# A change to a kernel

A Trainium2 kernel in raw Bass. Each change is traced through the code before it is run; then its result is given, and at the end why.

## The inputs

From the reference program:

~~~python
D_MODEL = 1024
BATCH = 1
SEQ = 512
DEPTH = 2
CTX_LEN = 256
GRID_W = 64
N_MIXERS = 4
N_GQA = (DEPTH + 3) // N_MIXERS
N_S5 = (DEPTH + 2) // N_MIXERS
N_SSD = (DEPTH + 1) // N_MIXERS
N_NA = DEPTH // N_MIXERS
N_MOD = 6
D_FF = 4 * D_MODEL
NORM_EPS = 1e-6
GQA_HEAD_DIM = 128
GQA_HEADS = D_MODEL // GQA_HEAD_DIM
GQA_KV_HEADS = 2
GQA_GROUP = GQA_HEADS // GQA_KV_HEADS
Q_BLOCK = 128
ROPE_THETA = 10000.0
S5_GROUP = 16
S5_GROUPS = D_MODEL // S5_GROUP
S5_STATE = 64
S5_DT_MIN = 0.001
S5_DT_MAX = 0.1
SSD_D_INNER = 2 * D_MODEL
SSD_HEAD_DIM = 64
SSD_HEADS = SSD_D_INNER // SSD_HEAD_DIM
SSD_GROUPS = 4
SSD_STATE = 128
SSD_CONV = 5
SSD_CHUNK = 128
SSD_CONV_CH = SSD_D_INNER + 2 * SSD_GROUPS * SSD_STATE
SSD_IN = SSD_D_INNER + SSD_CONV_CH + 2 * SSD_HEADS
SSD_DT_MIN = 0.001
SSD_DT_MAX = 0.1
NA_HEAD_DIM = 64
NA_HEADS = D_MODEL // NA_HEAD_DIM
NA_WIN_ROWS = 8
NA_WIN_COLS = 16
kernel_name = "hybrid_interleaved_flow_trunk"
~~~

The reference program's inputs, by name, type and shape:

~~~text
x: float32 [1, 512, 1024]
c: float32 [1, 1024]
ctx: float32 [1, 256, 1024]
c_ctx: float32 [1024]
ada_w: float32 [2, 1024, 6144]
ada_b: float32 [2, 6144]
norm_g: float32 [2, 4, 1024]
mlp_w1: float32 [2, 1024, 4096]
mlp_w2: float32 [2, 4096, 1024]
gqa_w_qkv: float32 [1, 1024, 1536]
gqa_q_norm: float32 [1, 128]
gqa_k_norm: float32 [1, 128]
gqa_w_o: float32 [1, 1024, 1024]
s5_a_re: float32 [1, 2, 64, 64]
s5_a_im: float32 [1, 2, 64, 64]
s5_log_dt: float32 [1, 2, 64]
s5_b_re: float32 [1, 2, 64, 64, 16]
s5_b_im: float32 [1, 2, 64, 64, 16]
s5_c_re: float32 [1, 2, 64, 16, 64]
s5_c_im: float32 [1, 2, 64, 16, 64]
s5_d: float32 [1, 1024]
s5_glu_w: float32 [1, 1024, 1024]
s5_glu_b: float32 [1, 1024]
ssd_w_in: float32 [0, 1024, 5184]
ssd_conv_w: float32 [0, 5, 3072]
ssd_conv_b: float32 [0, 3072]
ssd_dt_bias: float32 [0, 2, 32]
ssd_a_log: float32 [0, 2, 32]
ssd_d: float32 [0, 32]
ssd_norm_g: float32 [0, 2048]
ssd_w_out: float32 [0, 2048, 1024]
na_w_qkv: float32 [0, 1024, 3072]
na_rpb: float32 [0, 16, 15, 31]
na_w_o: float32 [0, 1024, 1024]
~~~

## The kernel

This version passes the check below. Parts that the changes do not touch are left out, as marked.

~~~python
import math
from contextlib import ExitStack
import numpy as np
import concourse.bass as bass
from concourse import mybir
F32 = mybir.dt.float32
F32R = mybir.dt.float32r
ACT = mybir.ActivationFunctionType
ALU = mybir.AluOpType
AX = mybir.AxisListType
P = 128
D = 1024
KT = D // P
SEQ, CTX = 512, 256
T = CTX + SEQ
CH = 8
NCC, NCL = CTX // CH, SEQ // CH
NCH = NCC + NCL
FF = 4 * D
EPS = 1e-6
HD = 128
HEADS, KVH = 8, 2
GROUPS, SC = 64, 16
NP = 64
# ... lines 25 to 30 left out
C3 = 8192
PI_LO = TWO_PI - PI_HI - PI_MID
def build(nc, a, out):
    ctx = ExitStack()
    with ctx:
        sems = {}
        def sem(name):
            if name not in sems:
                sems[name] = ctx.enter_context(nc.semaphore(name))
            return sems[name]
        def sb(stack, name, shape, dt=F32):
            return stack.enter_context(nc.sbuf_tensor(name, shape, dt))
        ps = ctx.enter_context(nc.psum_tensor("ps", [P, 8, 512], F32))
        xT = sb(ctx, "xT", [P, KT, T])
        sq = sb(ctx, "sq", [P, 2, T])
        tmp = sb(ctx, "tmp", [P, 2, T])
        rst = sb(ctx, "rst", [P, T])
        consts = sb(ctx, "squares_rot", [P, 3 * P])
        ident, ones, rotm = consts[:, 0:P], consts[:, P:2 * P], consts[:, 2 * P:3 * P]
# ... lines 50 to 55 left out
        mod = sb(ctx, "mod", [P, 2, 6, KT, 2])
        coef = sb(ctx, "coef", [P, 2, 4, KT, 2])
# ... lines 58 to 61 left out
        A = ExitStack()
        sil = sb(A, "sil", [P, KT, 32])
        raw = sb(A, "raw", [P, NRAW, UNIT])
        h_hi = sb(A, "h_hi", [P, KT, T], F32R)
        h_lo = sb(A, "h_lo", [P, KT, T], F32R)
# ... lines 67 to 80 left out
        with ExitStack() as s:
            ytok = sb(s, "ytok", [P, 8, CH, P])
            pv = sb(s, "pv", [P, 2 * GROUPS * SC + SC])
            qv = sb(s, "qv", [P, 2 * GROUPS, SC])
            powT = sb(s, "powT", [P, 2, 9, P])
            a8 = sb(s, "a8", [P, 2, 2, 2, 32])
            S = sb(s, "S", [P, 97 * P])
            with ExitStack() as s1:
                U = sb(s1, "U", [P, GROUPS, NCH])
                pw = sb(s1, "pw", [P, 2 * GROUPS, SC])
                qw = sb(s1, "qw", [P, 2 * GROUPS, SC])
                wp = sb(s1, "wp", [P, 8, P])
                wT = sb(s1, "wT", [P, 8, P])
                ml = sb(s1, "ml", [P, 8, CH, SC])
                sdm = sb(s1, "sdm", [P, 16, SC])
            with ExitStack() as s1:
                sst = sb(s1, "sst", [P, 2, GROUPS, NCL])
                xv = sb(s1, "xv", [P, 2, 2, 8, P])
        flat_tok = ytok[:, :, :, :].rearrange("p b t n -> p (b t n)")
# ... lines 100 to 106 stand in the diff
            return [(True, v[:, :, n0 + 256 * i:n0 + 256 * (i + 1)]) for i in range(n)]
        def ada_units(l, j0, j1):
            v = a["ada_w"][l].rearrange("(k p) n -> p k n", p=P)
            return [(False, v[:, :, 256 * i:256 * (i + 1)]) for i in range(4 * j0, 4 * j1)]
# ... lines 111 to 126 left out
        NG = FF // 256
# ... lines 128 to 141 left out
        G_GLU = G_MLP0 + 10 * NG + 24
# ... lines 143 to 186 left out
        SEG0 = [(0, CTX, 1), (CTX, SEQ, 0)]
# ... lines 188 to 213 left out
        def power(r, b, d, inward):
            g0 = d * GROUPS + 8 * b
            lo = 0 if inward else 1
# ... lines 217 to 239 left out
        def bc_src(lo, is_b, c):
            if is_b:
                v = S[:, 2048:2048 + 3072].rearrange("p (r s c) -> p r s c", r=3, s=NP)
                return v[:, lo:lo + 2, :, c].rearrange("p r s -> p (r s)")
            return S[:, C3 + 192 * c + NP * lo:C3 + 192 * c + NP * lo + P]
# ... lines 245 to 248 left out
            return q_rms[:, c:c + 1]
        def wide_units(u):
            return sum(nk == 6 for _, _, nk in att[:u])
        def tile64(i):
# ... lines 253 to 258 stand in the diff
            src = Sv[64 * g2:64 * g2 + 64, NCC:NCH, d, r, :]
            if d == 1:
                src = src[:, ::-1, :]
            dst = sst[64 * r:64 * r + 64, d, :, :].rearrange("p (q g) n -> p n q g", g=2)[:, :, :, g2]
            copy(dst, src).then_inc(sem("restacked" if eng is nc.vector else "restacked_act"), 1)
        block = ctx.enter_context(nc.Block())
        @block.sync
        def _(sp):
            def x_rows(t, is_ctx):
                src = a["ctx" if is_ctx else "x"][0].rearrange("(j t) n -> t j n", t=CH)[t]
                nch = NCC if is_ctx else NCL
                per = P // nch
                tile = t // per + (0 if is_ctx else 2)
                return tile, xtok[nch * (t % per):nch * (t % per + 1), tile, :], src
            def load(n, src, k):
                sp.dma_start(slot_view(n, k), src).then_inc(sem(f"raw_landed{n % NRAW}"), 16)
            def free_ada(u):
                if u % 2 == 0:
                    sp.wait_ge(sem("ada_used"), u // 2 + 1)
                elif u < 8:
                    sp.wait_ge(sem("rows_ready"), u // 2 + 1)
                else:
                    sp.wait_ge(sem("acc_ready"), seq.index(("rows", u // 2)) + 1)
            kinds = [s for s, _ in first]
            for is_ctx in (True, False):
                for t in range(CH):
                    tile, dst, src = x_rows(t, is_ctx)
                    sp.dma_start(dst, src).then_inc(sem(f"x_landed{tile}"), 16)
            for n, (is_split, src) in enumerate(first):
                if n >= NRAW:
                    o = n - NRAW
                    if kinds[o]:
                        sp.wait_ge(sem("w_split"), sum(kinds[:o]) + 1)
# ... lines 292 to 294 left out
            def free_split(m, i=0):
                sp.wait_ge(sem("w_split"), m + 1 + i)
            free_split(M_MLP0 - 4)
            load(N_MLP0, w1v[0][0], 8)
            base = N_MLP0 + 1
            m = M_MLP0 + 1
            def mlp0_slot_free(c, i, loop):
                if not loop and i == 0 and c < 4:
                    sp.wait_ge(sem("w_split"), M_MLP0 - 3 + c + 1)
                elif c % 4 == 1:
                    sp.wait_ge(sem("ada_used"), 2 * i + 12 + c // 4)
                elif c % 4 == 3:
                    if loop:
                        sp.wait_ge(sem("acc_ready"), 24 * (i - 1) + g_rows(1 + c // 4) + 1)
                    else:
                        sp.wait_ge(sem("acc_ready"), g_rows(c // 4 - 1) + 1)
                else:
                    sp.wait_ge(sem("w_split"), 4 * i + m + (c - 4) // 2 + 1)
# ... lines 313 to 329 left out
            for c, (src, k) in enumerate(tail):
                if c < 4:
                    if c == 1:
                        sp.wait_ge(sem("ada_used"), 24)
                    elif c == 3:
                        sp.wait_ge(sem("acc_ready"), g_rows(ADA_STEPS - 1) + 1)
                    else:
                        sp.wait_ge(sem("w_split"), mm - 2 + c // 2 + 1)
                else:
# ... lines 339 to 345 stand in the diff
            for r, name in enumerate(("s5_c_re", "s5_c_im")):
                sp.dma_start(S[:, 6144 + 1024 * r:6144 + 1024 * (r + 1)],
                             a[name][0].rearrange("d g c p -> (d g) (c p)")).then_inc(sem("s5_in"), 16)
            for r, name in enumerate(("s5_a_re", "s5_a_im")):
                sp.dma_start((are, aim)[r],
                             a[name][0].rearrange("d g p -> (d g) p")).then_inc(sem("s5_in"), 16)
            sp.wait_ge(sem("d_zero"), 1)
            with nc.allow_non_contiguous_dma(reason="1 KiB and 4 KiB of parameters"):
                sp.dma_start(dtl, a["s5_log_dt"][0].rearrange("d (g o) -> (d g) o", o=1)) \
                    .then_inc(sem("s5_in"), 16)
                dsrc = a["s5_d"][0].rearrange("(b s c) -> s c b", s=4, c=SC)
                for s in range(4):
                    sp.dma_start(dcol[32 * s:32 * s + SC, :], dsrc[s]).then_inc(sem("d_in"), 16)
            sp.wait_ge(sem("yT_ready"), KT)
# ... lines 360 to 373 left out
            for r in range(4):
                sp.wait_ge(sem("o_act"), r + 1)
                sp.wait_ge(sem("o_dve"), r + 1)
                for t in (2 * r, 2 * r + 1):
                    sp.dma_start(ov[t], xtok[64 * (t % 2):64 * (t % 2) + 64, r, :]).then_inc(sem("stored"), 16)
            sp.wait_ge(sem("stored"), 16 * CH)
        @block.gpsimd
        def _(pool):
            nc.gpsimd.memset(epsc[:, :], EPS).then_inc(sem("eps_set"), 1)
            def zero_y(n):
                pool.wait_ge(sem("x_added"), n)
                nc.gpsimd.memset(ybuf[:, :, :], 0.0).then_inc(sem("y_zero"), 1)
# ... lines 386 to 391 stand in the diff
                for d in range(2):
                    i = 2 * b + d
                    if i >= 1:
                        pool.wait_ge(sem("wp_sum"), i)
                    nc.gpsimd.tensor_tensor(mul_buf(tmp), per_t(qw, b, d), power(1, b, d, True), ALU.mult) \
                        .then_inc(sem("m2_ready"), 1)
            pvv = pv[:, 0:2 * GROUPS * SC].rearrange("p (g c) -> p g c", c=SC)
            pool.wait_ge(sem("wp_sum"), 16)
            pool.wait_ge(sem("bu_ready"), 16)
            pool.wait_ge(sem("h1_ready"), KT)
# ... lines 402 to 424 left out
        def _(pe):
# ... lines 426 to 436 left out
            def tile(m, j, g, k_tiles, moving, chunks, gi=0, wi=0, static=True):
# ... lines 438 to 445 left out
                q.then_inc(sem("acc_ready"), 1)
# ... lines 447 to 470 left out
            nc.tensor.transpose(ps[:, 6, 128:224], rows[0:96, 1, :], ident[0:96, 0:96]).then_inc(sem("cols_ready"), 1)
# ... lines 472 to 496 left out
            def h_tile_after(base):
                def f(k):
                    pe.wait_ge(sem("h_split"), base + k + 1)
# ... lines 500 to 503 left out
            for g, (kind, i) in enumerate(seq):
                if kind == "head":
                    tile(i // 2, i % 2, g, KT, h_tile if i else h_tile_after(0), L0)
                elif kind == "turn":
# ... lines 508 to 513 left out
                    mm(ps[:, b, :], rotm, qk[:, i, CTX:T], start=True, stop=True).then_inc(sem("acc_ready"), 1)
                elif kind == "squares":
# ... lines 516 to 519 left out
                    q.then_inc(sem("acc_ready"), 1)
                elif kind == "rows":
                    open_group(g)
                    n = unit_of_ada(2 * i)
                    ada_rows(2 * (g % 4), i, (n, n + 1)).then_inc(sem("acc_ready"), 1)
                elif kind == "cols":
                    pe.wait_ge(sem("acc_taken"), seq.index(("rows", i)) + 1)
                    open_group(g)
                    ada_cols(ps[:, 2 * (g % 4), 0:8], row_buf(i)).then_inc(sem("acc_ready"), 1)
                else:
# ... lines 530 to 534 left out
                    q.then_inc(sem("acc_ready"), 1)
# ... lines 536 to 580 left out
            def mlp(l, m0, n0, h_base, chunks):
# ... lines 582 to 591 left out
                def double(i, with_ada, static=False):
                    s0, m1 = (12, m0 + 25) if static else (0, m0 + 1)
                    for st in range(2):
                        hidden(m1 + 2 * st, s0 + st + 1, i, static)
                        if with_ada:
# ... lines 597 to 599 left out
                            ada_rows(2 * (g % 4), None, (n, n + 2), 32 * i).then_inc(sem("acc_ready"), 1)
# ... lines 601 to 604 left out
                            ada_cols(ps[:, 2 * (g % 4), 0:8], rst[:, 0:512]).then_inc(sem("acc_ready"), 1)
# ... lines 606 to 611 left out
                double(0, False, True)
                hidden(m0 + 29, 15)
                output(m0 + 30, 14)
                output(m0 + 31, 15)
# ... lines 616 to 656 stand in the diff
                if j >= 1:
                    pe.wait_ge(sem("wT_taken"), j)
                for g in range(8):
                    q = nc.tensor.transpose(ps[:, g // 4, P * (g % 4):P * (g % 4) + P], wp[:, g, :], ident)
# ... lines 661 to 663 left out
                for g in range(8):
                    g0 = SC * (GROUPS * d + 8 * b + g)
                    c0 = 256 * d + P * (g // 4)
                    q = mm(kernel_bank(b)[32 * (g % 4):32 * (g % 4) + 32, c0:c0 + P], pv[:, g0:g0 + 32], wp[:, g, :],
# ... lines 668 to 742 left out
            pe.wait_ge(sem("x_added"), 4 * KT)
# ... lines 744 to 750 left out
        def _(act):
            A_ = nc.scalar.activation
            act.dma_start(consts[:, :], a["consts"][:, 0:3 * P]).then_inc(sem("const_in"), 16)
            act.dma_start(cmask[:, :], a["consts"][:, 3 * P:3 * P + SC]).then_inc(sem("const_in"), 16)
            act.dma_start(rope[:, 0:2 * SEQ], a["consts"][:, 3 * P + SC:]).then_inc(sem("rope_in"), 16)
# ... lines 756 to 763 left out
            def split_hi(m, n, gi=0, ni=0):
                act.wait_ge(sem(f"raw_landed{n % NRAW}"), 16 * (n // NRAW + 1) + ni)
                if m >= 2:
                    act.wait_ge(sem("acc_ready"), groups_after(m - 2) + gi)
                A_(w_hi[:, m % 2, :], raw[:, n % NRAW, :], ACT.Copy).then_inc(sem("w_hi_done"), 1)
            def norm_rstd(n, src_ready):
                ch = norm_chunks(n)
                w = sum(c[1] for c in ch)
                for k in range(KT):
                    src_ready(k)
                    if k >= 2:
                        act.wait_ge(sem("sq_used"), KT * n + k - 1)
                    A_(sq[:, k % 2, 0:w], norm_src(n, k), ACT.Square).then_inc(sem("sq_ready"), 1)
                act.wait_ge(sem("sq_used"), KT * (n + 1))
                A_(by_chunk(rst[:, 0:w], ch), banks(0, ch), ACT.Ln, bias=epsc[:, :], scale=1.0 / D) \
# ... lines 779 to 788 stand in the diff
                    act.wait_ge(sem("sil_zero"), 1)
                    A_(sil[:, :, 0:2], cols[:, 0:16].rearrange("p (v k) -> p k v", v=2), ACT.Silu) \
                        .then_inc(sem("sil_ready"), 1)
                act.wait_ge(sem("xT_ready"), 2 * r + 1)
                A_(xT[:, 0:4, P * r:P * r + P], ps[:, (2 * r) % 6, :].rearrange("p (k t) -> p k t", k=4), ACT.Copy) \
                    .then_inc(sem("xT_act"), 1)
            act.wait_ge(sem("eps_set"), 1)
            def x_there(k):
                if k == 0:
                    act.wait_ge(sem("xT_act"), 6)
# ... lines 799 to 805 stand in the diff
                if hd >= 2:
                    act.wait_ge(sem("acc_ready"), seq.index(("turn", hd - 2)) + 1)
                A_(by_chunk(sq[:, hd % 2, :], L0), ring(seq.index(("head", hd)), L0), ACT.Square, scale=HD ** -0.5) \
                    .then_inc(sem("hsq_ready"), 1)
# ... lines 810 to 814 left out
            act.wait_ge(sem("acc_taken"), seq.index(("turn", HEADS - 1)) + 1)
            A_(q_rms[:, :], q_rms[:, :], ACT.Ln, bias=epsc[:, :]).then_inc(sem("hln_done"), 1)
            for hd in (HEADS, HEADS + 1):
                act.wait_ge(sem("acc_taken"), seq.index(("squares", hd)) + 1)
                A_(key_rms(hd), tmp[:, hd % 2, :], ACT.Ln, bias=epsc[:, :]).then_inc(sem("hln_done"), 1)
            act.wait_ge(sem("hln_done"), 3)
            for hd in (HEADS, HEADS + 1):
                A_(key_rms(hd), key_rms(hd), ACT.Exp, scale=-0.5).then_inc(sem("k_rstd"), 1)
            A_(q_rms[:, :], q_rms[:, :], ACT.Exp, scale=-0.5).then_inc(sem("q_rstd"), 1)
            act.wait_ge(sem("q_rstd"), 1)
            split_hi(6, unit_of_split(6))
            def softmax_exp(t):
# ... lines 827 to 831 left out
                A_(by_chunk(sq[:, t % 2, 0:P * nk], ch), banks(2 * (t % 2), ch), ACT.Exp,
                   bias=nmax[:, t % 2:t % 2 + 1], scale=q_scale(t), accum_out=rsum[:, t % 2:t % 2 + 1]).then_inc(sem("exp_done"), 1)
            softmax_exp(0)
            softmax_exp(1)
            for u, (hd, q0, nk) in enumerate(att):
# ... lines 837 to 846 left out
                A_(h_hi[:, hd, q0:q0 + 256], ps[:, 7, 0:256], ACT.Copy) \
# ... lines 848 to 855 left out
            def x_updated(base):
                def f(k):
                    act.wait_ge(sem("x_added"), base + k + 1)
# ... lines 859 to 865 stand in the diff
                def hidden(group, i=0):
                    for j in range(2):
                        g = g_hidden(l, group, j)
                        act.wait_ge(sem("acc_ready"), g + 1 + dg * i)
                        if group >= 1:
                            act.wait_ge(sem("acc_taken"), g_hidden(l, group - 1, j) + 1 + dg * i)
                        A_(by_chunk(sq[:, j, 0:w], chunks), ring(g, chunks), ACT.Relu).then_inc(sem("relu_done"), 1)
                        act.wait_ge(sem("acc_taken"), g + 1 + dg * i)
                        if group >= 2:
                            act.wait_ge(sem("acc_ready"), g_out(l, group - 2, KT - 1) + 1 + dg * i)
                        A_(a_hi[:, 2 * (group % 2) + j, 0:w], tmp[:, j, 0:w], ACT.Copy).then_inc(sem("a_hi_done"), 1)
# ... lines 877 to 897 left out
                    n = n0 + 29
                split_hi(m0 + 30, n + 1)
                hidden(15)
# ... lines 901 to 907 stand in the diff
            A_(mag, lr, ACT.Exp).then_inc(sem("mag_ready"), 1)
# ... lines 909 to 916 stand in the diff
                    act.wait_ge(sem("bu_ready"), j)
                A_(wT[:, :, :], ps[:, 0:2, :].rearrange("p a (b n) -> p (a b) n", n=P), ACT.Copy) \
                    .then_inc(sem("wT_taken"), 1)
            matrices_out(0)
            for j in range(16):
# ... lines 922 to 924 left out
                if d:
# ... lines 926 to 930 left out
                    A_(kernels(b)[:, :, P:15 * SC], kp[:, 1, :, SC:P], ACT.Copy).then_inc(sem("kf_copied"), 1)
                act.wait_ge(sem("bu_ready"), j + 1)
                for r in range(2):
                    src = ps[:, 3 + r, 0:4 * NCH].rearrange("p (q n) -> p n q", n=NCH)
# ... lines 935 to 941 left out
            for b in range(8):
                for h in range(4):
# ... lines 944 to 946 left out
                    src = ps[:, h, :].rearrange("p (t g c) -> p t g c", t=4, g=4)[:, :, :, 0:SC]
                    dst = ml[:, 4 * (h // 2):4 * (h // 2) + 4, 4 * (h % 2):4 * (h % 2) + 4, :] \
                        .rearrange("p g t c -> p t g c")
                    A_(dst, src, ACT.Copy).then_inc(sem("ml_taken"), 1)
# ... lines 951 to 957 left out
            for k in range(KT):
                act.wait_ge(sem("yT_ready"), k + 1)
                A_(ybuf[:, k, 0:SEQ], ps[:, 4 + k % 4, :], ACT.Gelu_apprx_tanh).then_inc(sem("g_ready"), 1)
                act.wait_ge(sem("g_ready"), k + 1)
                A_(h_hi[:, k, 0:SEQ], ybuf[:, k, 0:SEQ], ACT.Copy).then_inc(sem("h_hi_done"), 1)
            for u in range(4):
# ... lines 964 to 968 left out
                for j in range(2):
                    g = G_GLU + 2 * u + j
                    act.wait_ge(sem("acc_ready"), g + 1)
                    if 2 * u + j >= 2:
                        act.wait_ge(sem("acc_taken"), g - 1)
                    A_(sq[:, j, 0:SEQ], ring(g, L1)[:, 0, :], ACT.Sigmoid, bias=cols[:, 80 + 2 * u + j:81 + 2 * u + j]) \
                        .then_inc(sem("sig_ready"), 1)
# ... lines 976 to 982 stand in the diff
                act.wait_ge(sem("oT_ready"), 2 * r + 1)
                A_(xtok[:, r, 0:512], ps[:, 2 * r, :], ACT.Copy).then_inc(sem("o_act"), 1)
        @block.vector
        def _(dve):
            TT = nc.vector.tensor_tensor
            STT = nc.vector.scalar_tensor_tensor
            TS = nc.vector.tensor_scalar
            CP = nc.vector.tensor_copy
            linked = [0]
            def link(q):
                linked[0] += 1
                q.then_inc(sem("dve_step"), 1)
                dve.wait_ge(sem("dve_step"), linked[0])
            def split_lo(m, mi=0):
                dve.wait_ge(sem("w_hi_done"), m + 1 + mi)
                raw_n = unit_of_split(m)
                for p in range(2):
                    s = slice(1024 * p, 1024 * p + 1024)
                    q = TT(w_lo[:, m % 2, s], raw[:, raw_n % NRAW, s], w_hi[:, m % 2, s].bitcast(F32), ALU.subtract)
                q.then_inc(sem("w_split"), 1)
            def mods(l, j):
                b = adab[:, 48 * l + 8 * j:48 * l + 8 * j + 8].unsqueeze(2).to_broadcast([P, KT, 2])
                q = TT(mod[:, l, j, :, :], mod[:, l, j, :, :], b, ALU.add)
                if j == 2 or j == 5:
                    link(q)
                    g = gain(l, 1 if j == 2 else 3)
                    q = TT(coef[:, l, 1 if j == 2 else 3, :, :], mod[:, l, j, :, :], g, ALU.mult)
                elif j == 1 or j == 4:
                    link(q)
                    q = STT(coef[:, l, 0 if j == 1 else 2, :, :], mod[:, l, j, :, :], 1.0, gain(l, 0 if j == 1 else 2),
                            ALU.add, ALU.mult)
                q.then_inc(sem("mod_ready"), 1)
# ... lines 1015 to 1046 stand in the diff
                    if k >= 2:
                        dve.wait_ge(sem("x_added"), xbase + k - 1)
                    for t0, m, v in segs:
                        q = STT(tmp[:, k % 2, t0:t0 + m], ybuf[:, k, t0:t0 + m], coef[:, l, 2 * i + 1, k, v:v + 1],
                                rst[:, t0:t0 + m], ALU.mult, ALU.mult)
                    link(q)
                    TT(xT[:, k, x0:x0 + w], xT[:, k, x0:x0 + w], tmp[:, k % 2, 0:w], ALU.add).then_inc(sem("x_added"), 1)
            dve.wait_ge(sem("cols_ready"), 1)
            CP(cols[:, 0:90], ps[:, 6, 0:90])
            link(CP(adab[:, :], ps[:, 6, 128:224]))
            TS(cols[:, 89:90], cols[:, 89:90], HD ** -0.5, None, ALU.mult).then_inc(sem("cols_taken"), 1)
            for r in range(6):
                dve.wait_ge(sem("xT_ready"), 2 * r + 2)
                CP(xT[:, 4:8, P * r:P * r + P], ps[:, (2 * r + 1) % 6, :].rearrange("p (k t) -> p k t", k=4)) \
                    .then_inc(sem("xT_dve"), 1)
            for s in range(4):
                dve.wait_ge(sem("rows_ready"), s + 1)
                CP(row_buf(s), ps[:, 6 - s % 2, :]).then_inc(sem("rows_taken"), 1)
            dve.wait_ge(sem("cols_done"), 1)
            dve.wait_ge(sem("cols_taken"), 1)
# ... lines 1067 to 1075 stand in the diff
                if kind == "head":
                    gc = 88 if i < HEADS else 89
                    dve.wait_ge(sem("hsq_ready"), i + 1)
                    TS(by_chunk(qk[:, i, :], L0), ring(g, L0), cols[:, gc:gc + 1], None, ALU.mult) \
                        .then_inc(sem("acc_taken"), 1)
                    if i % 2:
                        split_lo((i + 1) // 2)
                elif kind == "turn":
                    q, b, t = qk[:, i, CTX:T], 2 * (g % 4), tmp[:, i % 2, 0:SEQ]
                    if i < HEADS:
                        CP(q_rms[:, 6 * i:6 * i + 6], ps[:, b + 1, 0:6])
                    if i >= 2:
                        dve.wait_ge(sem("q_roped"), i - 1)
                    TT(t, ps[:, b, :], rope[:, SEQ:2 * SEQ], ALU.mult).then_inc(sem("acc_taken"), 1)
# ... lines 1090 to 1092 left out
                    TT(q, q, t, ALU.add).then_inc(sem("q_roped"), 1)
                elif kind == "squares":
                    dve.wait_ge(sem("q_roped"), i + 1)
                    CP(by_chunk(tmp[:, i % 2, :], L0), ring(g, L0)).then_inc(sem("acc_taken"), 1)
                elif kind == "rows":
                    CP(row_buf(i), ps[:, 2 * (g % 4), :]).then_inc(sem("acc_taken"), 1)
                elif kind == "cols":
                    CP(mod_cols[:, 8 * i:8 * i + 8], ps[:, 2 * (g % 4), 0:8]).then_inc(sem("acc_taken"), 1)
                else:
                    CP(vt[:, i, :], ring(g, [(0, 256)])[:, 0, :]).then_inc(sem("acc_taken"), 1)
# ... lines 1103 to 1127 left out
            for u, (hd, q0, nk) in enumerate(att):
# ... lines 1129 to 1142 left out
                TT(h_lo[:, hd, q0:q0 + 256], ps[:, 7, 0:256],
                   h_hi[:, hd, q0:q0 + 256].bitcast(F32), ALU.subtract).then_inc(sem("o_taken"), 1)
            for u in range(4):
                split_lo(7 + u)
                for j in range(2):
                    g = G_WO + 2 * u + j
                    dve.wait_ge(sem("acc_ready"), g + 1)
                    CP(by_chunk(ybuf[:, 2 * u + j, :], L0), ring(g, L0)).then_inc(sem("acc_taken"), 1)
            add_branch(0, 0, 1, 0, SEG0, 0, T)
            apply_norm(0, 1, 2, KT, SEG0, 0, T)
            def mlp(l, m0, chunks):
# ... lines 1154 to 1167 left out
                def output(step, i=0, js=range(KT)):
                    for j in js:
                        g = g_out(l, step, j)
                        dve.wait_ge(sem("acc_ready"), g + 1 + dg * i)
# ... lines 1172 to 1176 left out
                        TT(y, y, ring(g, chunks), ALU.add).then_inc(sem("acc_taken"), 1)
                split_lo(m0 + 1)
                hidden(0)
                def double(i, rel):
                    for st in range(2):
# ... lines 1182 to 1185 left out
                        if l == 0 and rel < 6:
                            g = g_rows(step)
                            dve.wait_ge(sem("acc_ready"), g + 1 + dg * o)
                            CP(rst[:, 0:512], ps[:, 2 * (g % 4), :]).then_inc(sem("acc_taken"), 1)
                            output(step, o, range(4))
                            g, c0 = g_cols(step), 8 * (12 + step)
                            dve.wait_ge(sem("acc_ready"), g + 1 + dg * o)
                            dst = mod_cols[:, bass.ds(c0 + 16 * o, 8)] if rel == 1 else mod_cols[:, c0:c0 + 8]
                            CP(dst, ps[:, 2 * (g % 4), 0:8]).then_inc(sem("acc_taken"), 1)
# ... lines 1195 to 1201 left out
                split_lo(m0 + 30)
                hidden(15)
                split_lo(m0 + 31)
                output(14)
                output(15)
            mlp(0, M_MLP0, L0)
# ... lines 1208 to 1215 stand in the diff
            TS(li, aim, dtc, None, ALU.mult).then_inc(sem("lam_dt"), 1)
            dve.wait_ge(sem("lam_dt"), 1)
            link(TS(kk, li, 1.0 / TWO_PI, MAGIC, ALU.mult, ALU.add))
            link(TS(kk, kk, -MAGIC, None, ALU.add))
            link(STT(t0_, kk, -PI_HI, li, ALU.mult, ALU.add))
            link(STT(t1_, kk, -PI_MID, t0_, ALU.mult, ALU.add))
            link(STT(t2_, kk, -PI_LO, t1_, ALU.mult, ALU.add))
# ... lines 1223 to 1228 stand in the diff
            nc.vector.memset(pw9(0, 0), 1.0)
            nc.vector.memset(pw9(1, 0), 0.0)
            TT(pw9(0, 1), mag, cs, ALU.mult)
            link(TT(pw9(1, 1), mag, sn, ALU.mult))
            ar, ai = pw9(0, 1), pw9(1, 1)
            for e in range(2, 9):
                TT(t0_, pw9(0, e - 1), ar, ALU.mult)
                TT(t1_, pw9(1, e - 1), ai, ALU.mult)
                TT(t2_, pw9(0, e - 1), ai, ALU.mult)
                link(TT(den, pw9(1, e - 1), ar, ALU.mult))
# ... lines 1239 to 1245 stand in the diff
            link(TT(t2_, t0_, t1_, ALU.add))
            link(nc.vector.reciprocal(den, t2_))
            TT(t0_, arm1, are, ALU.mult)
            link(TT(t1_, ai, aim, ALU.mult))
            link(TT(t2_, t0_, t1_, ALU.add))
            link(TT(cre, t2_, den, ALU.mult))
# ... lines 1252 to 1290 stand in the diff
                    src = powT[p, r, 8, :].rearrange("p (d q g) -> p d q g", d=2, g=2)[:, :, :, g2]
                    if r == 0:
                        CP(a8[p, 0, :, 0, :], src)
                        CP(a8[p, 1, :, 1, :], src)
                    else:
# ... lines 1296 to 1314 stand in the diff
            def products(j, par, inward, dst, reader, n):
                b, d = (j % 16) // 2, j % 2
                own = j if j < 16 else j - 2 * POOL_BLOCKS
# ... lines 1318 to 1327 left out
                TT(dst, mul_buf(sq), mul_buf(tmp), ALU.add).then_inc(sem("wp_sum"), 1)
            pvv = pv[:, 0:2 * GROUPS * SC].rearrange("p (g c) -> p g c", c=SC)
            wp4 = wp[:, :, :].rearrange("p g (t c) -> p g t c", t=CH)
            def finish_kernels(b):
# ... lines 1332 to 1334 left out
                TT(lag0, lag0, sdm[:, 2 * b:2 * b + 2, :], ALU.add).then_inc(sem("kf_taken"), 1)
# ... lines 1336 to 1348 left out
            for i_ in range(NCH):
# ... lines 1350 to 1355 left out
                for part in range(2):
                    for d in range(2):
                        cur = Sv[:, i_ + 1, d, :, :]
                        dve.wait_ge(sem("scan"), c + 2 * part + d + 1)
                        TT(cur, cur, moved[:, d, part], ALU.add).then_inc(sem("scan"), 1)
# ... lines 1361 to 1373 left out
            for k in range(KT):
                dve.wait_ge(sem("h_hi_done"), 2 * KT + k + 1)
                TT(h_lo[:, k, 0:SEQ], ybuf[:, k, 0:SEQ], h_hi[:, k, 0:SEQ].bitcast(F32), ALU.subtract) \
                    .then_inc(sem("h_split"), 1)
# ... lines 1378 to 1390 left out
            for r in range(4):
                dve.wait_ge(sem("oT_ready"), 2 * r + 2)
                CP(xtok[:, r, 512:1024], ps[:, 2 * r + 1, :]).then_inc(sem("o_dve"), 1)
# ... lines 1394 to 1396 left out
def shape_constants():
    ident = np.eye(P, dtype=np.float32)
# ... lines 1399 to 1406 left out
    half = HD // 2
# ... lines 1408 to 1427 left out
~~~

## The check

Each version is built for the chip and then run in the instruction-level simulator with its race detector on. The run must end, and the outputs must be finite and agree with the reference within bounds. A version can fail by a data race, a semaphore race, a deadlock, NaN or inf, wrong values, a read of memory that it has not written, or a refusal by the build. The simulator fills memory that was never written with NaN and refuses most reads of bytes that still belong to an earlier tile.

## Change 1, to the kernel above

~~~diff
--- before.py
+++ after.py
@@ -100,7 +100,7 @@
         mod_cols = mod[:, :, :, :, :].rearrange("p l j k v -> p (l j k v)")
         htok = flat_tok.rearrange("p (g t c) -> p g t c", g=GROUPS, t=CH)
         Sv = S[:, :].rearrange("p (i d r q) -> p i d r q", d=2, r=2, q=32)
-        h1 = S[:, 0:KT * T].rearrange("p (k t c) -> p k t c", k=KT, t=CH)
+        h1 = U[:, :, :].rearrange("p g n -> p (g n)").rearrange("p (k t c) -> p k t c", k=KT, t=CH)
         units = []
         def square_units(w, n0, n):
             v = w.rearrange("(k p) n -> p k n", p=P)
@@ -253,6 +253,36 @@
             return S[:, 11456 + 64 * i:11456 + 64 * (i + 1)]
         are, aim, dtl, dtc = S[:, 11264:11328], S[:, 11328:11392], S[:, 11392:11393], S[:, 11393:11394]
         lr, li, mag, ang, ang2, sn, cs, t0_, t1_, t2_, den, cre, cim, arm1, kk = (tile64(i) for i in range(15))
+        C_TURNS, P_TURNS, B_TURNS = 8, 6, 8
+        H_TURN0 = C_TURNS + P_TURNS + B_TURNS
+        U_TURN0 = H_TURN0 + 2 * CH
+        TURNS = U_TURN0 + 16
+        def act_turn(i):
+            return i < C_TURNS or i % 2 == 1
+        def wait_turned(eng, i):
+            n = sum(act_turn(j) == act_turn(i) for j in range(i + 1))
+            eng.wait_ge(sem("turned_act" if act_turn(i) else "turned_dve"), n)
+        def turn_bank(i):
+            return 2 + i % 4
+        def turn_out(i):
+            full = ps[:, turn_bank(i), :]
+            if i < C_TURNS or C_TURNS + P_TURNS <= i < H_TURN0:
+                if i < C_TURNS:
+                    v, c0 = divmod(i, 4)
+                    dst = (pv[:, 0:2 * GROUPS * SC].rearrange("p (g c) -> p g c", c=SC), qv[:, :, :])[v]
+                else:
+                    v, c0 = divmod(i - C_TURNS - P_TURNS, 4)
+                    dst = (pw[:, :, :], qw[:, :, :])[v]
+                return dst[:, :, 4 * c0:4 * c0 + 4], full.rearrange("p (c n) -> p n c", c=4)
+            if i < C_TURNS + P_TURNS:
+                r, e = divmod(i - C_TURNS, 3)
+                ne = (4, 4, 1)[e]
+                return powT[:, r, 4 * e:4 * e + ne, :], full[:, 0:P * ne].rearrange("p (e n) -> p e n", n=P)
+            if i < U_TURN0:
+                t, half = divmod(i - H_TURN0, 2)
+                return htok[0:NCH, 32 * half:32 * half + 32, t, :], full[0:NCH, :].rearrange("p (g c) -> p g c", c=SC)
+            b = i - U_TURN0
+            return U[:, 4 * b:4 * b + 4, :], full[:, 0:4 * NCH].rearrange("p (g n) -> p g n", g=4)
         def restack(eng, copy, d, g2, r):
             eng.wait_ge(sem("scan"), SCAN_INCS * NCH)
             eng.wait_ge(sem("yl_ready"), 16)
@@ -339,7 +369,7 @@
                     sp.wait_ge(sem("w_split"), mm + c - 4 + 1)
                 load(n + c, src, k)
             assert n + 7 == N_GLU and mm + 7 == M_GLU
-            sp.wait_ge(sem("x_added"), 2 * KT)
+            sp.wait_ge(sem("acc_ready"), G_GLU)
             for r, name in enumerate(("s5_b_re", "s5_b_im")):
                 sp.dma_start(S[:, 1024 * r:1024 * (r + 1)],
                              a[name][0].rearrange("d g p c -> (d g) (p c)")).then_inc(sem("s5_in"), 16)
@@ -386,6 +416,29 @@
             nc.gpsimd.memset(sil[:, :, :], 0.0).then_inc(sem("sil_zero"), 1)
             nc.gpsimd.memset(dcol[:, :], 0.0).then_inc(sem("d_zero"), 1)
             zero_y(KT)
+            pool.wait_ge(sem("s5_in"), 16 * 7)
+            c3 = S[:, C3:C3 + 3072].rearrange("p (c r s) -> p c r s", r=3, s=NP)
+            cr, ci = (S[:, 6144 + 1024 * r:7168 + 1024 * r].rearrange("p (c s) -> p c s", s=NP) for r in range(2))
+            nc.gpsimd.tensor_copy(c3[:, :, 0, :], cr)
+            nc.gpsimd.tensor_scalar(c3[:, :, 1, :], ci, -1.0, None, ALU.mult)
+            nc.gpsimd.tensor_scalar(c3[:, :, 2, :], cr, -1.0, None, ALU.mult)
+            nc.gpsimd.memset(pv[:, 2 * GROUPS * SC:], 0.0).then_inc(sem("c_ready"), 1)
+            br, bi, f1 = (S[:, 1024 * c:1024 * c + 1024].rearrange("p (s c) -> p s c", s=NP) for c in (0, 1, 5))
+            bb = S[:, 2048:5120].rearrange("p (r s c) -> p r s c", r=3, s=NP)
+            wide = lambda v: v.unsqueeze(2).to_broadcast([P, NP, SC])
+            pool.wait_ge(sem("gains_ready"), 1)
+            n = 0
+            for dst, c_r, c_i, op in ((2, cim, cre, ALU.add), (1, cre, cim, ALU.subtract)):
+                if n:
+                    pool.wait_ge(sem("b_step"), n)
+                nc.gpsimd.tensor_tensor(bb[:, dst, :, :], br, wide(c_r), ALU.mult).then_inc(sem("b_step"), 1)
+                nc.gpsimd.tensor_tensor(f1, bi, wide(c_i), ALU.mult).then_inc(sem("b_step"), 1)
+                n += 2
+                pool.wait_ge(sem("b_step"), n)
+                nc.gpsimd.tensor_tensor(bb[:, dst, :, :], bb[:, dst, :, :], f1, op).then_inc(sem("b_step"), 1)
+                n += 1
+            pool.wait_ge(sem("b_step"), n)
+            nc.gpsimd.tensor_scalar(S[:, 2048:3072], S[:, 4096:5120], -1.0, None, ALU.mult).then_inc(sem("b_ready"), 1)
             pool.wait_ge(sem("prep_over"), 1)
             pool.wait_ge(sem("h1_ready"), KT)
             for b in range(8):
@@ -616,41 +669,48 @@
             mlp(0, M_MLP0, N_MLP0, KT, L0)
             pe.wait_ge(sem("acc_taken"), G_GLU)
             norm_sum(3)
+            def turn(i, srcs):
+                if i >= 4:
+                    wait_turned(pe, i - 4)
+                for c, (src, p, w) in enumerate(srcs):
+                    q = nc.tensor.transpose(ps[0:w, turn_bank(i), P * c:P * c + p], src, ident[0:p, 0:p])
+                q.then_inc(sem("turned"), 1)
+            pe.wait_ge(sem("c_ready"), 1)
+            i = 0
+            for lo in (0, 1):
+                for c0 in range(0, SC, 4):
+                    turn(i, [(bc_src(lo, False, c), P, P) for c in range(c0, c0 + 4)])
+                    i += 1
             norm_sum(4)
-            def turn(i, srcs, name="turned"):
-                if i >= 4:
-                    pe.wait_ge(sem("turn_taken"), i - 3)
-                for c, (src, p, w) in enumerate(srcs):
-                    q = nc.tensor.transpose(ps[0:w, i % 4, P * c:P * c + p], src, ident[0:p, 0:p])
-                q.then_inc(sem("turned"), 1)
-            pe.wait_ge(sem("rstd_ready"), 5)
-            pe.wait_ge(sem("prep_ready"), 1)
-            i = 0
+            pe.wait_ge(sem("powers_ready"), 1)
             for r in range(2):
                 for e0 in (0, 4, 8):
                     turn(i, [(pow_src(r, e), P, P) for e in range(e0, min(e0 + 4, 9))])
                     i += 1
-            for v, (lo, is_b) in enumerate(((1, True), (0, True), (0, False), (1, False))):
+            pe.wait_ge(sem("b_ready"), 1)
+            for lo in (1, 0):
                 for c0 in range(0, SC, 4):
-                    turn(i, [(bc_src(lo, is_b, c), P, P) for c in range(c0, c0 + 4)])
+                    turn(i, [(bc_src(lo, True, c), P, P) for c in range(c0, c0 + 4)])
                     i += 1
-            pe.wait_ge(sem("turn_taken"), i)
             pe.wait_ge(sem("h1_ready"), KT)
+            wait_turned(pe, i - 1)
+            wait_turned(pe, i - 2)
             for t in range(CH):
                 for half in range(2):
                     turn(i, [(h1[:, 4 * half + k, t, :], P, NCH) for k in range(4)])
                     i += 1
-            pe.wait_ge(sem("turn_taken"), i)
+            wait_turned(pe, i - 1)
+            wait_turned(pe, i - 2)
             for b in range(16):
-                if i >= 4:
-                    pe.wait_ge(sem("turn_taken"), i - 3)
+                wait_turned(pe, i - 4)
                 for c in range(4):
-                    q = nc.tensor.transpose(ps[:, i % 4, NCH * c:NCH * c + NCH],
+                    q = nc.tensor.transpose(ps[:, turn_bank(i), NCH * c:NCH * c + NCH],
                                             htok[0:NCH, 4 * b + c, :, :].rearrange("p t c -> p (t c)"),
                                             ident[0:NCH, 0:NCH])
                 q.then_inc(sem("turned"), 1)
                 i += 1
-            pe.wait_ge(sem("turn_taken"), i)
+            wait_turned(pe, i - 1)
+            wait_turned(pe, i - 2)
             def input_matrices(j):
                 b, d = j // 2, j % 2
                 pe.wait_ge(sem("wp_sum"), j + 1)
@@ -779,10 +839,19 @@
                     .then_inc(sem("rln_done"), 1)
                 act.wait_ge(sem("rln_done"), n + 1)
                 A_(rst[:, 0:w], rst[:, 0:w], ACT.Exp, scale=-0.5).then_inc(sem("rstd_ready"), 1)
-            def h_heads(base, w):
+            def h_heads(l, i, base, segs):
                 for k in range(KT):
-                    act.wait_ge(sem("h_full"), base + k + 1)
-                    A_(h_hi[:, k, 0:w], tmp[:, k % 2, 0:w], ACT.Copy).then_inc(sem("h_hi_done"), 1)
+                    act.wait_ge(sem("h_scaled"), base + k + 1)
+                    for t0, m, v in segs:
+                        q = A_(h_hi[:, k, t0:t0 + m], tmp[:, k % 2, t0:t0 + m], ACT.Identity,
+                               bias=mod[:, l, 3 * i, k, v:v + 1])
+                    q.then_inc(sem("h_hi_done"), 1)
+            def turns_out(i0, i1):
+                for i in range(i0, i1):
+                    if act_turn(i):
+                        act.wait_ge(sem("turned"), i + 1)
+                        dst, src = turn_out(i)
+                        A_(dst, src, ACT.Copy).then_inc(sem("turned_act"), 1)
             for r in range(6):
                 if r == 0:
                     act.wait_ge(sem("cols_taken"), 1)
@@ -799,7 +868,7 @@
                     act.wait_ge(sem("xT_dve"), 6)
             norm_rstd(0, x_there)
             split_hi(0, 8)
-            h_heads(0, T)
+            h_heads(0, 0, 0, SEG0)
             act.wait_ge(sem("sq_used"), KT)
             for hd in range(HEADS + KVH):
                 act.wait_ge(sem("acc_ready"), seq.index(("head", hd)) + 1)
@@ -859,7 +928,7 @@
                 return f
             norm_rstd(1, y_there(G_WO))
             norm_rstd(2, x_updated(0))
-            h_heads(KT, T)
+            h_heads(0, 1, KT, SEG0)
             def mlp(l, m0, n0, chunks, period):
                 w = sum(c[1] for c in chunks)
                 dg = double_groups(l)
@@ -901,7 +970,6 @@
                 split_hi(m0 + 31, n + 2)
             mlp(0, M_MLP0, N_MLP0, L0, 8)
             norm_rstd(3, y_there(G_GLU - 8))
-            norm_rstd(4, x_updated(KT))
             act.wait_ge(sem("s5_in"), 16 * 7)
             A_(dtc, dtl, ACT.Exp).then_inc(sem("dt_ready"), 1)
             act.wait_ge(sem("lam_dt"), 1)
@@ -909,8 +977,16 @@
             act.wait_ge(sem("angles"), 1)
             A_(sn, ang, ACT.Sin)
             A_(cs, ang2, ACT.Sin).then_inc(sem("sin_ready"), 1)
-            def turned(i):
-                act.wait_ge(sem("turned"), i + 1)
+            turns_out(0, C_TURNS)
+            norm_rstd(4, x_updated(KT))
+            for k in range(KT):
+                act.wait_ge(sem("h1_scaled"), k + 1)
+                for t0, m, v in SEG0:
+                    c0 = 0 if v else NCC
+                    q = A_(h1[:, k, :, c0:c0 + m // CH], tmp[:, k % 2, t0:t0 + m].rearrange("p (t c) -> p t c", t=CH),
+                           ACT.Identity, bias=mod[:, 1, 0, k, v:v + 1])
+                q.then_inc(sem("h1_ready"), 1)
+            turns_out(C_TURNS, TURNS)
             def matrices_out(j):
                 act.wait_ge(sem("wT_ready"), j + 1)
                 if j >= 1:
@@ -976,7 +1052,7 @@
             act.wait_ge(sem("acc_taken"), G_MLP1)
             norm_rstd(5, y_there(G_GLU))
             norm_rstd(6, x_updated(2 * KT))
-            h_heads(2 * KT, SEQ)
+            h_heads(1, 1, 2 * KT, [(0, SEQ, 0)])
             mlp(1, M_MLP1, N_MLP1, L1, 4)
             norm_rstd(7, y_there(G_MLP1 + 10 * NG - 8))
             for r in range(4):
@@ -1015,32 +1091,26 @@
             def gain(l, i):
                 c0 = 16 + (4 * l + i) * KT
                 return cols[:, c0:c0 + KT].unsqueeze(2).to_broadcast([P, KT, 2])
-            def apply_norm(l, i, n, base, segs, x0, w, split=True):
+            def scale(l, i, k, segs, x0):
+                for t0, m, v in segs:
+                    q = STT(tmp[:, k % 2, t0:t0 + m], xT[:, k, x0 + t0:x0 + t0 + m], coef[:, l, 2 * i, k, v:v + 1],
+                            rst[:, t0:t0 + m], ALU.mult, ALU.mult)
+                return q
+            def apply_norm(l, i, n, base, segs, x0, w):
                 dve.wait_ge(sem("rstd_ready"), n + 1)
                 def rest(k):
                     dve.wait_ge(sem("h_hi_done"), base + k + 1)
-                    TT(h_lo[:, k, 0:w], tmp[:, k % 2, 0:w], h_hi[:, k, 0:w].bitcast(F32), ALU.subtract) \
-                        .then_inc(sem("h_split"), 1)
+                    for t0, m, v in segs:
+                        q = STT(h_lo[:, k, t0:t0 + m], tmp[:, k % 2, t0:t0 + m], mod[:, l, 3 * i, k, v:v + 1],
+                                h_hi[:, k, t0:t0 + m].bitcast(F32), ALU.add, ALU.subtract)
+                    q.then_inc(sem("h_split"), 1)
                 for k in range(KT):
-                    if k >= 2 and split:
+                    if k >= 2:
                         dve.wait_ge(sem("h_split"), base + k - 1)
-                    elif k >= 2:
-                        dve.wait_ge(sem("h1_ready"), k - 1)
-                    link(TT(tmp[:, k % 2, 0:w], xT[:, k, x0:x0 + w], rst[:, 0:w], ALU.mult))
-                    for t0, m, v in segs:
-                        src = tmp[:, k % 2, t0:t0 + m]
-                        dst = src
-                        if not split:
-                            nch = m // CH
-                            c0 = 0 if v else NCC
-                            dst = h1[:, k, :, c0:c0 + nch]
-                            src = src.rearrange("p (t c) -> p t c", t=CH)
-                        q = TS(dst, src, coef[:, l, 2 * i, k, v:v + 1], mod[:, l, 3 * i, k, v:v + 1], ALU.mult, ALU.add)
-                    q.then_inc(sem("h_full" if split else "h1_ready"), 1)
-                    if split and k >= 1:
+                    scale(l, i, k, segs, x0).then_inc(sem("h_scaled"), 1)
+                    if k >= 1:
                         rest(k - 1)
-                if split:
-                    rest(KT - 1)
+                rest(KT - 1)
             def add_branch(l, i, n, xbase, segs, x0, w):
                 dve.wait_ge(sem("rstd_ready"), n + 1)
                 for k in range(KT):
@@ -1067,9 +1137,9 @@
             link(CP(mod_cols[:, 0:32], ps[:, 7, 0:32]))
             mods(0, 0)
             mods(0, 1)
+            split_lo(0)
             dve.wait_ge(sem("mod_ready"), 2)
             apply_norm(0, 0, 0, 0, SEG0, 0, T)
-            split_lo(0)
             dve.wait_ge(sem("rope_in"), 16)
             for g, (kind, i) in enumerate(seq):
                 dve.wait_ge(sem("acc_ready"), g + 1)
@@ -1208,8 +1278,6 @@
             for j in range(6):
                 mods(1, j)
             dve.wait_ge(sem("mod_ready"), 12)
-            add_branch(0, 1, 3, KT, SEG0, 0, T)
-            dve.wait_ge(sem("x_added"), 2 * KT)
             dve.wait_ge(sem("s5_in"), 16 * 7)
             dve.wait_ge(sem("dt_ready"), 1)
             TS(lr, are, dtc, None, ALU.mult)
@@ -1223,6 +1291,7 @@
             link(TS(ang, t2_, 3.1415925, -3.1415925, ALU.min, ALU.max))
             link(STT(t0_, ang, -1.0, ang, ALU.mult, ALU.max))
             TS(ang2, t0_, -1.0, math.pi / 2, ALU.mult, ALU.add).then_inc(sem("angles"), 1)
+            add_branch(0, 1, 3, KT, SEG0, 0, T)
             dve.wait_ge(sem("mag_ready"), 1)
             dve.wait_ge(sem("sin_ready"), 1)
             pw9 = lambda r, e: flat_tok[:, (r * 9 + e) * P:(r * 9 + e) * P + NP]
@@ -1239,7 +1308,7 @@
                 TT(pw9(0, e), t0_, t1_, ALU.subtract)
                 link(TT(pw9(1, e), t2_, den, ALU.add))
             pw2 = flat_tok[:, 0:18 * P].rearrange("p (n u s) -> p n u s", u=2, s=NP)
-            CP(pw2[:, :, 1, :], pw2[:, :, 0, :])
+            CP(pw2[:, :, 1, :], pw2[:, :, 0, :]).then_inc(sem("powers_ready"), 1)
             TS(arm1, ar, -1.0, None, ALU.add)
             TT(t0_, are, are, ALU.mult)
             link(TT(t1_, aim, aim, ALU.mult))
@@ -1252,39 +1321,21 @@
             TT(t0_, ai, are, ALU.mult)
             link(TT(t1_, arm1, aim, ALU.mult))
             link(TT(t2_, t0_, t1_, ALU.subtract))
-            link(TT(cim, t2_, den, ALU.mult))
-            br = S[:, 0:1024].rearrange("p (s c) -> p s c", s=NP)
-            bi = S[:, 1024:2048].rearrange("p (s c) -> p s c", s=NP)
-            bb = S[:, 2048:5120].rearrange("p (r s c) -> p r s c", r=3, s=NP)
-            f1 = S[:, 5120:6144].rearrange("p (s c) -> p s c", s=NP)
-            wide = lambda v: v.unsqueeze(2).to_broadcast([P, NP, SC])
-            link(TT(bb[:, 1, :, :], br, wide(cre), ALU.mult))
-            link(TT(f1, bi, wide(cim), ALU.mult))
-            link(TT(bb[:, 1, :, :], bb[:, 1, :, :], f1, ALU.subtract))
-            link(TT(bb[:, 2, :, :], br, wide(cim), ALU.mult))
-            link(TT(f1, bi, wide(cre), ALU.mult))
-            link(TT(bb[:, 2, :, :], bb[:, 2, :, :], f1, ALU.add))
-            TS(S[:, 2048:3072], S[:, 4096:5120], -1.0, None, ALU.mult)
-            c3 = S[:, C3:C3 + 3072].rearrange("p (c r s) -> p c r s", r=3, s=NP)
-            cr, ci = (S[:, 6144 + 1024 * r:7168 + 1024 * r].rearrange("p (c s) -> p c s", s=NP) for r in range(2))
-            CP(c3[:, :, 0, :], cr)
-            TS(c3[:, :, 1, :], ci, -1.0, None, ALU.mult)
-            TS(c3[:, :, 2, :], cr, -1.0, None, ALU.mult)
-            nc.vector.memset(pv[:, 2 * GROUPS * SC:], 0.0).then_inc(sem("prep_ready"), 1)
-            i = 0
-            def taken(q):
-                q.then_inc(sem("turn_taken"), 1)
-            for r in range(2):
-                for e0, ne in ((0, 4), (4, 4), (8, 1)):
-                    dve.wait_ge(sem("turned"), i + 1)
-                    taken(CP(powT[:, r, e0:e0 + ne, :], ps[:, i % 4, 0:P * ne].rearrange("p (e n) -> p e n", n=P)))
-                    i += 1
-            for dst in (pw[:, :, :], qw[:, :, :], pv[:, 0:2 * GROUPS * SC].rearrange("p (g c) -> p g c", c=SC), qv[:, :, :]):
-                for c0 in range(0, SC, 4):
-                    dve.wait_ge(sem("turned"), i + 1)
-                    taken(CP(dst[:, :, c0:c0 + 4], ps[:, i % 4, :].rearrange("p (c n) -> p n c", c=4)))
-                    i += 1
-            dve.wait_ge(sem("turn_taken"), i)
+            TT(cim, t2_, den, ALU.mult).then_inc(sem("gains_ready"), 1)
+            def turns_out(i0, i1):
+                for i in range(i0, i1):
+                    if not act_turn(i):
+                        dve.wait_ge(sem("turned"), i + 1)
+                        dst, src = turn_out(i)
+                        CP(dst, src).then_inc(sem("turned_dve"), 1)
+            dve.wait_ge(sem("rstd_ready"), 5)
+            for k in range(KT):
+                if k >= 2:
+                    dve.wait_ge(sem("h1_ready"), k - 1)
+                scale(1, 0, k, SEG0, 0).then_inc(sem("h1_scaled"), 1)
+            turns_out(C_TURNS, C_TURNS + P_TURNS)
+            wait_turned(dve, C_TURNS + P_TURNS - 1)
+            wait_turned(dve, C_TURNS + P_TURNS - 2)
             for g2 in range(2):
                 p = slice(64 * g2, 64 * g2 + 64)
                 for r in range(2):
@@ -1296,19 +1347,8 @@
                         TS(a8[p, 1, :, 0, :], src, -1.0, None, ALU.mult)
                         q = CP(a8[p, 0, :, 1, :], src)
             q.then_inc(sem("prep_over"), 1)
-            apply_norm(1, 0, 4, 0, SEG0, 0, T, split=False)
-            dve.wait_ge(sem("h1_ready"), KT)
-            for t in range(CH):
-                for half in range(2):
-                    dve.wait_ge(sem("turned"), i + 1)
-                    taken(CP(htok[0:NCH, 32 * half:32 * half + 32, t, :],
-                             ps[0:NCH, i % 4, :].rearrange("p (g c) -> p g c", c=SC)))
-                    i += 1
-            for b in range(16):
-                dve.wait_ge(sem("turned"), i + 1)
-                taken(CP(U[:, 4 * b:4 * b + 4, :], ps[:, i % 4, 0:4 * NCH].rearrange("p (g n) -> p g n", g=4)))
-                i += 1
-            dve.wait_ge(sem("turn_taken"), i)
+            turns_out(C_TURNS + P_TURNS, TURNS)
+            wait_turned(dve, TURNS - 1)
             dve.wait_ge(sem("prep_over"), 1)
             dve.wait_ge(sem("d_in"), 16 * 4)
             nc.vector.memset(Sv[:, 0, :, :, :], 0.0).then_inc(sem("s_zero"), 1)
~~~

### Trace

**Step 1. The diff, hunk by hunk.**
- `h1` becomes a view of `U` instead of `S`.
- New turn helpers: `act_turn`, `wait_turned`, `turn_bank` (banks 2 to 5), `turn_out`; semaphores `turned_act` and `turned_dve` replace `turn_taken`.
- SP loads S5 parameters into `S` after `acc_ready` G_GLU instead of `x_added` 2*KT.
- Pool gains the C layout, the `pv` tail, the B gains, `c_ready`, `b_step`, `b_ready`, and a wait on `gains_ready`.
- PE: C turns come between `norm_sum(3)` and `norm_sum(4)`, then power, B, H and U turns.
- ACT: `h_heads` applies the bias; new `turns_out`; norm 4 and the `h1` writes come after the C turns.
- DVE: `scale` added, `apply_norm` rewritten; `split_lo(0)` moved earlier; `add_branch(0,1,...)` moved after `angles`; `powers_ready` and `gains_ready` added; `prep_over` now follows the power turns; C turns and odd turns left to ACT.

**Step 2. Sizes and the `h1` alias.** `U` holds 64*96 = 6144 values per partition, and `KT*T` = 8*768 = 6144. U turns overwrite `h1`. Can one land before an H transpose has read it? PE issues U turn 38 only after `wait_turned` for 37 and 36, whose copies follow all H transposes. The bytes are dead by then.

**Step 3. Turn numbering.** C is 0..7, P 8..13, B 14..21, H 22..37, U 38..53. `lo in (0, 1)` for C matches `(pv, qv)`; `lo in (1, 0)` for B matches `(pw, qw)`. For i=13, `divmod(5, 3)` gives r=1, e=2, `ne`=1, hence `powT[:, 1, 8:9, :]`. For i=37, `divmod(15, 2)` gives t=7, half=1. For i=53, b=15 gives `U[:, 60:64]`. All agree with the PE loops. Norm sums read back through `banks(0, ch)`, whose 768 columns need banks 0 and 1, away from 2..5; the body of `norm_sum` is left out.

**Step 4. Early loads into `S`.** `acc_ready` G_GLU marks the last MLP0 group on PE. The allocation lines that would show which older buffers lie under `S` are left out. Nothing printed shows a live reader there.

**Step 5. The split of `apply_norm`.** k=0: DVE writes `tmp[:, 0]`, `h_scaled` base+1; ACT adds `mod` in Identity, `h_hi_done` base+1; DVE `rest(0)` computes (tmp+mod)-h_hi. k=2 waits `h_split` base+1, after both readers of `tmp[:, 0]`. For k=7 the wait is base+6. A `[P,1]` bias is legal for ACTIVATE. Before the first pass, `mod_ready` 2 is waited. The moved `split_lo(0)` needs `w_hi_done` 1, which ACT supplies before `h_heads`, so no cycle forms.

**Step 6. Progress through the preparation.** ACT norm 3 needs nothing from the new code. SP then fills `s5_in` to 112; `d_zero` is already set before `zero_y(KT)`. ACT and DVE exchange `dt_ready`, `lam_dt`, `angles`, `sin_ready`. Pool gives `c_ready`, PE runs turns 0..7, and ACT empties them. DVE's `add_branch` feeds norm 4, then `h1_scaled` and `h1_ready` alternate without PE. PE turn 12 needs DVE's turn 8, which comes after `scale`; turn 13 needs ACT's 9, after the `h1` loop. No deadlock appears.

**Step 7. Pool arithmetic.** `bb[2]` = br*cim + bi*cre; waits 2 and 3 order `f1` before its reuse. `bb[1]` = br*cre - bi*cim with waits 3 and 5; wait 6 precedes the negation into `S[:, 2048:3072]`. These waits respect the Trainium skill's GPSIMD page, which says Pool program order does not itself order one core against another's writes. `gains_ready` sits on the `cim` product, after `cre`. PE reads B only after `b_ready`. This part stands.

**Step 8. DVE after the turns.** DVE waits only on `wait_turned(dve, 53)`, an ACT turn. Are its own even turns ordered? ACT's 53 needs PE's turn 53; PE's turn 52 waited on DVE's turn 48. So even turns up to 48, including the DVE-written parts of `pw` and `qw`, have landed. Turns 50 and 52 write `U`, and PE waits for 52 itself.

**Step 9. Pool reading `qw`.** After `b_ready`, Pool executes `pool.wait_ge(sem("prep_over"), 1)`, `pool.wait_ge(sem("h1_ready"), KT)`, then `for b in range(8)` / `for d in range(2)`. At i=0 the test `if i >= 1` skips the `wp_sum` wait, and it issues `tensor_tensor(mul_buf(tmp), per_t(qw, b, d), power(1, b, d, True), ALU.mult)`. Which writes of `qw` do the two waits cover?

`qw` is filled by B turns 18..21: DVE does 18 and 20, ACT does 19 and 21. Before the change, DVE waited `turn_taken` for every P, B and C turn before incrementing `prep_over`. Now the order on DVE is `turns_out(C_TURNS, C_TURNS + P_TURNS)`, waits for turns 13 and 12, the `a8` copies, `q.then_inc(sem("prep_over"), 1)`, and only then `turns_out(C_TURNS + P_TURNS, TURNS)`. So turns 18 and 20 are issued on DVE after the `prep_over` increment.

`h1_ready` reaches KT on ACT before `turns_out(C_TURNS, TURNS)`, hence before ACT's 19 and 21. `b_ready` is Pool's own and precedes the B transposes.

**Step 10. Can another path rescue it?** `powT` is safe, since `prep_over` covers turns 12 and 13, and `tmp` is free at `h1_ready` KT. For `qw`, no wait on `turned_act`, `turned_dve` or `turned` stands in Pool's stream between `b_ready` and the first product; the lines there are contiguous in print. `wp_sum` protects only i >= 1. Each turn fills 4 of 16 SC columns for all 128 groups. The body of `per_t` is left out, but a product for 8 groups over all channels needs all four quarters. The Pool read and the DVE/ACT writes are unordered on every schedule, and the read will normally come before turn 18 has been copied.

**Step 11. Weighing.** The numbering, the alias and the wait chains hold. The moved `prep_over` no longer stands for `qw` being complete, while Pool still relies on it. The bytes read may also be unwritten or hold old contents, which would be a stale read or NaN. The missing order itself is certain, and the race detector should name it first: Pool's read of `qw` against the turn copies 18..21. The forecast is a data race.

Verdict before the run: it fails with a data race (chance of passing: 5 in 100).

### Result

The version read memory that it had not written, or went out of bounds.

~~~text
RuntimeError: Attempt to read data for sbuf tensor qw (id: 44) accessed memory that's potentially conflicting with
  - a_hi (line 42, 
~~~

## Trying a fix

Step 9 found this fault: the refused `qw` read is Pool's first product, and `a_hi` is an earlier tenant whose bytes turns 18 to 21 have not overwritten. The message is cut inside the `a_hi` entry. Pool needs waits on turns 20 and 21; `prep_over` can stay early.

~~~diff
--- before.py
+++ after.py
@@ -441,4 +441,6 @@
             nc.gpsimd.tensor_scalar(S[:, 2048:3072], S[:, 4096:5120], -1.0, None, ALU.mult).then_inc(sem("b_ready"), 1)
             pool.wait_ge(sem("prep_over"), 1)
+            wait_turned(pool, H_TURN0 - 1)
+            wait_turned(pool, H_TURN0 - 2)
             pool.wait_ge(sem("h1_ready"), KT)
             for b in range(8):
~~~

Pool will wait for `turned_act` 15 and `turned_dve` 7, so every B copy into `qw` precedes the first product. The counts come from `wait_turned`. No cycle is visible: Pool has already given `b_ready`, and turns 14 to 21 need nothing later from it. What remains is a second fault behind this one, likely in the early loads into `S` or in left-out lines; a pass is more probable. Chance of passing: 85 in 100.

The patched version passed the check.

The run confirms that Pool's first product was the refused reader, since the patch changes Pool's waits alone; the patched version was not run on a chip. The patch cures the fault and keeps the early `prep_over`. The overlap given up, that product beside the last B copies, was never sound. Incrementing `prep_over` after turns 20 and 21 would also do, at the cost of the early signal.

## Why change 1 failed

A count covers only the writes ordered before its increment. Before the change, DVE waited `turn_taken` for all preparation turns before `prep_over`; after it, DVE waits only for turns 12 and 13, and the copies of turns 18 to 21 into `qw` are not covered. The Trainium skill's page "Trainium Architecture — The Big Picture" says engines synchronize only through semaphores, so a chip could multiply stale data into the kernel matrices (not run).

The trace in hindsight. Steps 9 and 10 reached the real cause. The wrong step is 11. It ranked the race report first with "the race detector should name it first", although step 10 had said "the read will normally come before turn 18 has been copied".

If the read comes first, no write of `qw` has yet happened for it to race with. `qw` lies over bytes of `a_hi`, as the message shows (the allocation of `a_hi` is not printed), and the B turns are the first writes of `qw` in the printed lines. The check's text says that most reads of bytes still belonging to an earlier tile are refused. Steps 9 and 10 with that sentence pointed to that refusal. Step 11 mentioned unwritten bytes and old contents, and then assumed, without checking, that the detector speaks before that refusal.

To carry over. When a change splits a block of copies so that a semaphore is incremented before some of them, check each waiter on it against what those later copies read and write, unless another wait orders them. If the uncovered write is a buffer's first, the bytes belonged to an earlier tile and the read tends to precede the write, expect the stale-tile refusal rather than the race report.
